# A change to a kernel

A Trainium2 kernel in Tile. Each change is traced through the code before it is run; then its result is given, and at the end why.

## The inputs

From the reference program:

~~~python
D_MODEL = 1024
BATCH = 1
SEQ = 256
DEPTH = 2
N_MIXERS = 2
N_META = 16
D_FF = 2816
CONV_WIDTH = 3
HEAD_DIM = 64
V_DIM = 2 * HEAD_DIM
N_HEADS = D_MODEL // (2 * HEAD_DIM)
ROT_DIM = HEAD_DIM // 4
ROPE_THETA = 500000.0
Q_BLOCK = 128
FRONT_PAD = Q_BLOCK - N_META
N_CONV_LAYERS = (DEPTH + N_MIXERS - 1) // N_MIXERS
N_ATTN_LAYERS = DEPTH // N_MIXERS
NORM_EPS = 1e-6
SUBLN_EPS = 1e-5
NEG_INF = -1e30
HGRN_HEADS = 4
HGRN_KEY = 128
HGRN_VAL = 128
HGRN_KW = HGRN_HEADS * HGRN_KEY
HGRN_VW = HGRN_HEADS * HGRN_VAL
HGRN_CHUNK = 64
POOL_WINDOWS = (2, 4, 8, 16)
POOL_GROUP = 128
POOL_WIDTH = POOL_GROUP * len(POOL_WINDOWS)
FOX_HEADS = 16
FOX_HEAD_DIM = 64
FOX_WIDTH = FOX_HEADS * FOX_HEAD_DIM
FOX_BLOCK = 128
EVEN_IN = 2 * HGRN_KW + 2 * HGRN_VW + 2 * POOL_WIDTH
EVEN_MIX = HGRN_VW + POOL_WIDTH
ODD_IN = 4 * FOX_WIDTH + FOX_HEADS
N_EVEN = (DEPTH + 1) // 2
N_ODD = DEPTH // 2
EPS = 1e-6
_drawn_inputs = setup_inputs
def setup_inputs(seed=0):
    out = dict(first_inputs(seed))
    for name, value in second_inputs(seed + 1).items():
        if name != "x":
            out[name + "_2"] = value
    return out
def setup_inputs(seed=0):
    import zlib
    import numpy as np
    out = dict(_drawn_inputs(seed))
    spreads = {}
    factors = {'attn_subln_g': 4.893,
     'ln_ffn2': 3.231,
     'norm_g_2': 5.641,
     'ada_b_2': 5.787,
     'hgrn_lb_2': 8.0,
     'hgrn_onorm_g_2': 8.0,
     'pool_scale_2': 8.0,
     'fox_b_f_2': 4.202,
     'fox_qnorm_g_2': 8.0,
     'fox_knorm_g_2': 8.0}
    for name, (base, spread) in spreads.items():
        noise = np.random.default_rng([zlib.crc32(name.encode()), seed]).standard_normal(out[name].shape)
        drawn = base * np.exp(spread * noise) if base else spread * noise
        out[name] = __import__('jax').numpy.asarray(drawn.astype(out[name].dtype))
    for name, factor in factors.items():
        out[name] = (out[name] * factor).astype(out[name].dtype)
    return out
~~~

## The kernel

This version passes the check below. Parts that the changes do not touch are left out, as marked.

~~~python
import math
from collections import deque
from contextlib import ExitStack
import numpy as np
import concourse.bass as bass
import concourse.tile as tile
from concourse import mybir
F32 = mybir.dt.float32
F32R = mybir.dt.float32r
BF16 = mybir.dt.bfloat16
U32 = mybir.dt.uint32
AF = mybir.ActivationFunctionType
ARS = AF.Abs_reciprocal_sqrt
ALU = mybir.AluOpType
AX = mybir.AxisListType
P = 128
D = 1024
KT = D // P
NMETA = 16
T = 272
TX = 256
DFF = 2816
FT = DFF // P
SUB = 16
UNIT = 8
NCHUNK = 201
NUNIT = 401
NH = 6
NL = 5
ROW = 320
XCOL, HCOL = 16, 0
WARM_SUMS, WARM_NORM, WARM_START = 4, 14, 24
LAMBDA_INIT = 0.8 - 0.6 * math.exp(-0.3)
LEVELS = (1, 2, 4, 8, 16, 32, 64)
WINDOWS = (2, 4, 8, 16)
class Cols:
    def __init__(self):
        self.at, self.n = {}, 0
    def add(self, name, n):
        self.at[name] = (self.n, self.n + n)
        self.n += n
CV = Cols()
# ... lines 43 to 61 left out
CT = Cols()
# ... lines 63 to 70 left out
    def put(name, v):
        c, o = (CT, t) if name in CT.at else (CT2, t2)
        a, b = c.at[name]
        o[: v.shape[0], a:b] = v.reshape(v.shape[0], -1)
# ... lines 75 to 93 left out
        same = p[:, None] // (2 * m) == p[None, :] // (2 * m)
# ... lines 95 to 100 left out
class Weights:
    def __init__(self, nc, pool, src):
        self.nc, self.pool, self.src = nc, pool, src
        self.plan = []
        self.raw, self.h, self.l = {}, {}, {}
        self.c = self.hn = self.ln = 0
    def load(self, parts=(SUB,), between=None):
        t = self.pool.tile([P, SUB * P], F32, tag="raw", name=f"raw{self.c}", bufs=3)
        a = 0
        for n in parts:
            b = a + n * P
            self.nc.sync.dma_start(out=t[:, a:b], in_=self.src[self.c, :, a:b])
            a = b
            if between and (f := between.pop(0)):
                f()
        self.raw[self.c] = t
        self.c += 1
    def chunk(self, c):
        while self.c <= min(c + 1, NCHUNK - 1):
            self.load()
        return self.raw[c]
    def part(self, u):
        w = UNIT * P
        return self.chunk(u // 2)[:, (u % 2) * w : (u % 2 + 1) * w]
    def split(self, uh, ul):
        while self.hn <= min(uh, NUNIT - 1):
            u, self.hn = self.hn, self.hn + 1
            r = self.part(u)
            self.h[u] = self.pool.tile([P, UNIT * P], F32R, tag="wh", name=f"wh{u}", bufs=NH)
            self.nc.scalar.copy(self.h[u], r)
        while self.ln <= min(ul, NUNIT - 1):
            u, self.ln = self.ln, self.ln + 1
            r = self.part(u)
            self.l[u] = self.pool.tile([P, UNIT * P], F32R, tag="wl", name=f"wl{u}", bufs=NL)
            self.nc.vector.tensor_tensor(out=self.l[u], in0=r, in1=self.h[u].bitcast(F32), op=ALU.subtract)
    def ahead(self):
        u = (len(self.plan) - 1) // UNIT
        self.split(u + NH - 1, u + NL - 1)
    def half(self, a):
        if a == 0:
            self.h[0] = self.pool.tile([P, UNIT * P], F32R, tag="wh", name="wh0", bufs=NH)
            self.l[0] = self.pool.tile([P, UNIT * P], F32R, tag="wl", name="wl0", bufs=NL)
            self.hn = self.ln = 1
        s = slice(a * UNIT * P // 2, (a + 1) * UNIT * P // 2)
        r = self.part(0)[:, s]
        self.nc.scalar.copy(self.h[0][:, s], r)
        self.nc.vector.tensor_tensor(out=self.l[0][:, s], in0=r, in1=self.h[0][:, s].bitcast(F32), op=ALU.subtract)
    def take(self, key):
        i = len(self.plan)
        self.plan.append(key)
        u, s = divmod(i, UNIT)
        if s == 0 and u > 0:
            self.split(u + NH - 2, u + NL - 2)
        return self.h[u][:, s * P : (s + 1) * P], self.l[u][:, s * P : (s + 1) * P]
def build(tc, nc, ap, stop=99):
    V, A, G, PE, S = nc.vector, nc.scalar, nc.gpsimd, nc.tensor, nc.sync
    mult, add, sub = ALU.mult, ALU.add, ALU.subtract
    def stt(out, a, s, b, op0, op1, **k):
        V.scalar_tensor_tensor(out=out, in0=a, scalar=s, in1=b, op0=op0, op1=op1, **k)
    def tt(e, out, a, b, op):
        e.tensor_tensor(out=out, in0=a, in1=b, op=op)
    def ts(e, out, a, s1, op0, s2=None, op1=None):
        if op1 is None:
            e.tensor_scalar(out=out, in0=a, scalar1=s1, scalar2=None, op0=op0)
        else:
            e.tensor_scalar(out=out, in0=a, scalar1=s1, scalar2=s2, op0=op0, op1=op1)
    sets = {AF.Silu: "silu_and_others", AF.Sigmoid: "sigmoid_and_others", AF.Exp: "natural_log_exp_and_others", AF.Ln: "natural_log_exp_and_others", ARS: "abs_reciprocal_sqrt_and_small"}
    loaded = [None]
    def table(f):
        if f in sets and loaded[0] != sets[f]:
            loaded[0] = sets[f]
            A.preload_act_table_set(sets[f])
    def act(out, a, f, **k):
        table(f)
        A.activation(out=out, in_=a, func=f, **k)
    glob = tc.tile_pool(name="glob", bufs=1)
    psp = tc.tile_pool(name="psum", bufs=4, space=bass.MemoryType.PSUM)
    with glob as gp, psp as ps, tc.tile_pool(name="tmp", bufs=2) as tp, tc.manual_schedule():
        def acc(tag="acc"):
            return ps.tile([P, 512], F32, tag=tag, name=tag)
        block1 = ExitStack()
        bp = block1.enter_context(tc.tile_pool(name="block1", bufs=1))
        def tmp(tag, n=T, dt=F32, bufs=2, pool=None):
            return (pool or tp).tile([P, n], dt, tag=tag, name=tag, bufs=bufs)
        cv = gp.tile([P, CV.n], F32, name="cv")
        ct = gp.tile([P, CT.n], F32, name="ct")
        H = gp.tile([P, KT, T], F32, name="H")
        xparts = [gp.tile([P, KT * ROW], F32R, name=n) for n in ("xh", "xl")]
        def rows(t, a, n, w=ROW):
            return t.rearrange("p (k t) -> p k t", t=w)[:, :, a : a + n]
        xh = xl = None
        def place_x(n):
            nonlocal xh, xl
            if n == T:
                xh, xl = (rows(t, XCOL, T) for t in xparts)
            else:
                xh, xl = (t[:, XCOL : XCOL + KT * n].rearrange("p (k t) -> p k t", t=n) for t in xparts)
        place_x(T)
        fs = bp.tile([P, KT, T], F32, name="fs")
        W = Weights(nc, gp, ap["wst"])
# ... lines 201 to 208 left out
        def cvc(name, j=0, n=1):
            a = CV.at[name][0] + j
            return cv[:, a : a + n]
        def ctc(name, a=0, n=None):
            lo, hi = CT.at[name]
            return ct[:, lo + a : (hi if n is None else lo + a + n)]
        ones, ident = ctc("ones"), ctc("ident")
        V.memset(ones, 1.0)
        sm = gp.tile([P, 16], F32, name="sm")
# ... lines 218 to 222 left out
        half = gp.tile([P, 4 * KT], F32, name="half")
        for n, (i, w) in enumerate(((0, "ffn1"), (0, "ffn2"), (1, "ffn1"), (1, "ffn2"))):
            ts(V, half[:, n * KT : (n + 1) * KT], cvc(f"{w}{i}1", 0, KT), 0.5, mult)
        mod = gp.tile([P, 2, 24], F32, name="mod")
        idle = gp.tile([P, 256], BF16, name="idle")
        G.memset(idle, 0.0)
        def warm(n):
            if n:
                p = acc("m")
                for _ in range(n):
                    PE.matmul(p[:, :256], idle[:, :P], idle, start=True, stop=True)
        def mm3(out, w, a, b, start, stop):
            PE.matmul(out, w[0], a, start=start, stop=False)
            PE.matmul(out, w[0], b, start=False, stop=False)
            PE.matmul(out, w[1], a, start=False, stop=stop)
        def ada(dp):
            cond = dp.tile([P, D], F32, name="cond")
# ... lines 240 to 244 left out
            def load(i):
                if i < len(steps):
                    raws[i] = dp.tile([P, D], F32, tag="aw", name="aw", bufs=2)
                    S.dma_start(out=raws[i], in_=ap["ada"][steps[i]])
# ... lines 249 to 261 left out
        identb, trib = gp.tile([P, P], BF16, name="identb"), gp.tile([P, P], BF16, name="trib")
        lam, lt = gp.tile([P, 4], F32, name="lam"), tmp("bt", bufs=3)[:, :64]
        lbt = gp.tile([P, 6, 4], F32, name="lbt")
# ... lines 265 to 288 left out
        def root(out, src, dim, epscol, direct):
            if direct:
                act(out, src, ARS, scale=1.0 / dim, bias=epscol)
            else:
                act(out, src, AF.Ln, scale=1.0 / dim, bias=epscol)
                act(out, out, AF.Exp, scale=-0.5)
# ... lines 295 to 311 left out
        def rstd(*a, **k):
            g = rstd_stages(*a, **k)
            while True:
                try:
                    next(g)
                except StopIteration as e:
                    return e.value
        class Stats:
            def __init__(self, n):
                self.n, self.k, self.last = n, 0, None
                self.sacc = tmp("sacc")[:, :n]
            def add(self, src, last=False):
                if self.k == 0:
                    act(self.sacc, src, AF.Square)
                else:
                    sq = tmp("sq", bufs=3)[:, : self.n]
                    act(sq, src, AF.Square)
                    if last:
                        self.last = sq
                    else:
                        tt(G, self.sacc, self.sacc, sq, add)
                self.k += 1
            def sums(self):
                pm = acc("m")[:, : self.n]
                PE.matmul(pm, ones, self.sacc, start=True, stop=self.last is None)
                if self.last is not None:
                    PE.matmul(pm, ones, self.last, start=False, stop=True)
                return pm
        def post_tile(st, p, k, tok, gpost):
            st.add(p, k == KT - 1)
            act(fs[:, k, tok], p, AF.Copy, scale=gpost[:, k : k + 1])
# ... lines 343 to 369 left out
            def update(k):
                h = H[:, k, tok]
                if st is not None:
                    t = tmp("bt", bufs=3)[:, :n]
                    stt(t, fs[:, k, tok], -16.0, r, mult, mult)
                    tt(V, h, h, t, add)
                return h
            def low(k):
                if first and k == 0:
                    tt(G, xl[:, 0, dst], x0, xh[:, 0, dst].bitcast(F32), sub)
                else:
                    stt(xl[:, k, dst], H[:, k, tok], gpre[:, k : k + 1], xh[:, k, dst].bitcast(F32), mult, sub)
# ... lines 382 to 396 left out
            def final():
                if not last and not prologue:
                    low(KT - 1)
                if first:
                    pre.add(update(0))
# ... lines 402 to 409 left out
        def pre_rstd(pre, n, direct=False):
            return rstd(pre.sums(), n, D, 1e-6, eps6, tag="rpre", direct=direct)
        active = []
        def slot():
            for g in list(active):
                if next(g, 1) == 1:
                    active.remove(g)
        def dense(keys, rhs, n, tag="acc"):
            p = acc(tag)[:, :n]
            for k, key in enumerate(keys):
                a, b = rhs(k)
                mm3(p, W.take(key), a, b, k == 0, k == len(keys) - 1)
                if k == 3 and active:
                    slot()
            return p
# ... lines 425 to 427 left out
            order = order or list(range(nk))
            for i, k in enumerate(order):
                a, b = rhs(k)
                if i < early:
                    ws = [W.take(keys[k]) for keys in keysets]
                    for part in range(2):
                        for p, w in zip(pl, ws):
                            PE.matmul(p, w[part], a, start=part == 0 and i == 0, stop=False)
                    for p, w in zip(pl, ws):
                        PE.matmul(p, w[0], b, start=False, stop=False)
                else:
                    for p, keys in zip(pl, keysets):
                        mm3(p, W.take(keys[k]), a, b, False, i == nk - 1)
                if feed:
                    feed.pop(0)()
                if active:
                    slot()
            return pl
        def xrhs(tok):
            return lambda k: (xh[:, k, tok], xl[:, k, tok])
        def ready_rhs(oh, ol, ready):
            def rhs(k):
                while k not in ready:
                    slot()
                return oh[:, k], ol[:, k]
            return rhs
        side = deque()
        def side_step():
            if side:
                try:
                    next(side[0])
                except StopIteration:
                    side.popleft()
        def ffn(i, name, tok, pre, gpost, between=None):
            n = tok.stop - tok.start
            with tc.tile_pool(name="ffn", bufs=1) as fp:
                w = n if n == TX else ROW
                hh, hl = (rows(fp.tile([P, FT * w], F32R, name=m), HCOL, n, w) for m in ("hh", "hl"))
                gu = lambda half, j: [(f"{name}_w_gu", i, k, half * FT + j) for k in range(KT)]
                x = xrhs(tok if n == T else slice(0, n))
                state = {}
                r = None
                def part1(j, pg, pu):
                    t1 = tmp("f1", pool=bp)[:, :n]
                    tt(V, t1, pg, r, mult)
                    s = tmp("f2", pool=bp)[:, :n]
                    act(s, t1, AF.Silu)
                    tt(G, s, s, r, mult)
                    state[j] = (s, pu)
                def part2(j):
                    s, pu = state.pop(j)
                    hid = tmp("f3", pool=bp)[:, :n]
                    tt(V, hid, s, pu, mult)
                    act(hh[:, j], hid, AF.Copy)
                    tt(V, hl[:, j], hid, hh[:, j].bitcast(F32), sub)
                def norm():
                    nonlocal r
                    r = pre_rstd(pre, n, True)
                steps = lambda j: side_step() if i or name == "ffn2" or j >= 8 else None
                first = dense_group([gu(h, j) for j in range(3) for h in range(2)], x, n, tags=("acc", "m") * 3, early=3)
                norm()
                pg3 = dense(gu(0, 3), x, n)
                part1(0, *first[0:2])
                pg4 = dense(gu(0, 4), x, n)
                part1(1, *first[2:4])
                part2(0)
                pu = dense(gu(1, 3), x, n, "m")
                part1(2, *first[4:6])
                part2(1)
                part1(3, pg3, pu)
                part2(2)
                pu = dense(gu(1, 4), x, n, "m")
                part1(4, pg4, pu)
                part2(3)
                for j in range(5, FT):
                    pg = dense(gu(0, j), x, n)
                    steps(j)
                    pu = dense(gu(1, j), x, n, "m")
                    part1(j, pg, pu)
                    part2(j - 1)
                    if j < 8:
                        steps(j)
                if between is None:
                    table(ARS)
                part2(FT - 1)
                st = Stats(n)
                for m in range(KT):
                    if m == 1 and between:
                        between()
                        table(ARS)
                    p = dense([(f"{name}_w_down", i, k, m) for k in range(FT)], lambda k: (hh[:, k], hl[:, k]), n)
                    if m == KT - 1:
                        W.ahead()
                    post_tile(st, p, m, tok, gpost)
                    if m < KT - 1:
                        side_step()
                return st
        def out_proj(wname, rhs, n, finish, order=None, mid=None, ahead=True, tags=("acc",) * 4):
            keys = lambda m: [(wname, 0, k, m) for k in range(KT)]
            for m, p in enumerate(dense_group([keys(m) for m in range(4)], rhs, n, order, tags)):
                finish(m, p)
            for m in range(4, KT):
                p = dense(keys(m), rhs, n)
                if m == KT - 2 and mid:
                    table(mid)
                if m == KT - 1 and ahead:
                    W.ahead()
                finish(m, p)
        def conv(pre):
            tok = slice(0, T)
            with tc.tile_pool(name="conv", bufs=1) as cp:
                oh, ol = (rows(cp.tile([P, KT * ROW], F32R, name=m), 0, T) for m in ("oh", "ol"))
                ub = [cp.tile([P, T + 2], F32, name=f"ub{j}") for j in range(2)]
                for u in ub:
                    G.memset(u[:, 0:2], 0.0)
                x = xrhs(tok)
                keys = lambda part, j: [("conv_w_in", 0, k, part * KT + j) for k in range(KT)]
                def evac(j, pb, pc, px):
                    t1 = tmp("f1", pool=bp)
                    tt(V, t1, pc, r, mult)
                    t2 = tmp("f2", pool=bp)
                    tt(V, t2, t1, px, mult)
                    u = ub[j % 2]
                    tt(G, u[:, 2:], t2, r, mult)
                    br = tmp("f3", pool=bp)
                    tt(V, br, pb, r, mult)
                    yield
                    y = tmp("cy", pool=cp)
                    ts(V, y, u[:, 2:], cvc("convw2", j), mult)
                    stt(y, u[:, 1 : T + 1], cvc("convw1", j), y, mult, add)
                    stt(y, u[:, 0:T], cvc("convw0", j), y, mult, add)
                    m = tmp("cm", pool=cp)
                    tt(G, m, br, y, mult)
                    yield
                    yield
                    act(oh[:, j], m, AF.Copy)
                    yield
                    tt(V, ol[:, j], m, oh[:, j].bitcast(F32), sub)
                def start(*a):
                    g = evac(*a)
                    next(g)
                    active.append(g)
                r = None
                def norm():
                    nonlocal r
                    r = pre_rstd(pre, T, True)
                first = dense_group([keys(part, j) for j in range(2) for part in range(3)], x, T, tags=("acc", "acc", "m", "acc", "m", "m"), early=3)
                norm()
                for j in range(2, KT):
                    pb = dense(keys(0, j), x, T)
                    slot()
                    if j == 2:
                        start(0, *first[:3])
                    pc = dense(keys(1, j), x, T, "m")
                    slot()
                    if j == 2:
                        side_step()
                        start(1, *first[3:])
                    px = dense(keys(2, j), x, T, "m")
                    side_step()
                    start(j, pb, pc, px)
                st = Stats(T)
                out_proj("conv_w_out", lambda k: (oh[:, k], ol[:, k]), T, lambda m, p: post_tile(st, p, m, tok, cvc("mix01", 0, KT)), tags=("acc", "acc", "acc", "m"))
                return st
        def diff_attention(pre):
            full, tok = slice(0, T), slice(NMETA, T)
            with tc.tile_pool(name="attn", bufs=1) as cp:
                oh = cp.tile([P, KT, TX], F32R, name="aoh")
                ol = cp.tile([P, KT, TX], F32R, name="aol")
                C = cp.tile([P, T], F32, name="ropec")
                Sn = cp.tile([P, T], F32, name="ropes")
                swap = [i + 8 if i < 8 else i - 8 if i < 16 else i for i in range(32)]
                def raw(p, n, tag):
                    t = cp.tile([P, n], F32, tag=tag + "0", name=tag + "0", bufs=2)
                    act(t, p, AF.Copy)
                    return t
                qz = [[cp.tile([P, TX], F32, name=f"qz{b}{c}") for c in range(2)] for b in range(2)]
                am2 = [cp.tile([P, 2 * P], F32, name=f"atm{b}") for b in range(3)]
                vm2 = [cp.tile([P, P], F32, name=f"vtm{b}") for b in range(3)]
                for b in range(2):
                    G.memset(qz[b][0][64:], 0.0)
                    G.memset(qz[b][1][:64], 0.0)
                for t in am2 + vm2:
                    G.memset(t, 0.0)
                def rope(t, tk, n, tag, e=G, halves=None):
                    sh = tmp("sh", pool=cp)[:, :n]
                    V.stream_shuffle(out=sh, in_=t, mask=swap)
                    out = cp.tile([P, n], F32, tag=tag + "2", name=tag + "2", bufs=2)
                    tt(e, out, t, C[:, tk], mult)
                    tt(e, sh, sh, Sn[:, tk], mult)
                    if halves:
                        for c in range(2):
                            d = slice(64 * c, 64 * c + 64)
                            tt(e, halves[c][d], out[d], sh[d], add)
                        return halves
                    tt(e, out, out, sh, add)
                    return out
                vts = {}
                def values(h, v):
                    yield
                    if h == 0:
                        yield
                        yield
                    pv = acc("m")
                    PE.transpose(pv[:, 0:P], v[:, 16:144], ident)
                    PE.transpose(pv[:, P : 2 * P], v[:, 144:272], ident)
                    PE.transpose(pv[:16, 2 * P : 3 * P], v[:, 0:16], ident)
                    vt = cp.tile([P, 2 * P], F32, tag="vt", name="vt", bufs=3)
                    act(vt, pv[:, : 2 * P], AF.Copy)
                    act(vm2[h % 3][:16], pv[:16, 2 * P : 3 * P], AF.Copy)
                    if h < KT - 2:
                        yield
                    vts[h] = vt
                ks = {}
                def key(h, k0):
                    yield
                    ks[h] = rope(k0, full, T, "k")
                def head(h, q0):
                    fast = h == KT - 1
                    if h < KT - 1:
                        yield
                    q, k = rope(q0, tok, TX, "q", V if h == 0 else G, qz[h % 2]), ks.pop(h)
                    for _ in range(5 if 0 < h < KT - 1 else 4):
                        yield
                    scs = [acc("m"), acc("m")]
                    ex0 = cp.tile([P, 2, 144], F32, tag="ex0", name="ex0", bufs=2)
                    ex1 = cp.tile([P, 2, T], F32, tag="ex1", name="ex1", bufs=2)
                    st4 = cp.tile([P, 12], F32, tag="st4", name="st4", bufs=2)
                    views = []
                    for tl in range(2):
                        for c in range(2):
                            nk = 144 + 128 * tl
                            sc = scs[c][:, tl * 144 : tl * 144 + nk]
                            PE.matmul(sc, q[c][:, tl * P : (tl + 1) * P], k[:, :nk], start=True, stop=False)
                            PE.matmul(sc[:, nk - P : nk], identb, trib, start=False, stop=True)
                            views.append((tl, c, sc))
                    for i, (tl, c, sc) in enumerate(views):
                        V.tensor_reduce(out=st4[:, i : i + 1], in_=sc, axis=AX.X, op=ALU.max, negate=True)
                    ts(V, st4[:, 0:4], st4[:, 0:4], 0.125, mult)
                    if not fast:
                        yield
                    for i, (tl, c, sc) in enumerate(views):
                        act((ex0 if tl == 0 else ex1)[:, c], sc, AF.Exp, bias=st4[:, i : i + 1], scale=0.125, accum_out=st4[:, 4 + i : 5 + i])
                    if not fast:
                        yield
                    V.reciprocal(out=st4[:, 8:12], in_=st4[:, 4:8])
                    ab = []
                    for tl, ex in ((0, ex0), (1, ex1)):
                        tt(V, st4[:, 9 + 2 * tl : 10 + 2 * tl], st4[:, 9 + 2 * tl : 10 + 2 * tl], nlam, mult)
                        ts(V, ex[:, 0], ex[:, 0], st4[:, 8 + 2 * tl : 9 + 2 * tl], mult)
                        stt(ex[:, 0], ex[:, 1], st4[:, 9 + 2 * tl : 10 + 2 * tl], ex[:, 0], mult, add)
                        ab.append(ex[:, 0])
                    yield
                    yield
                    yield
                    if h < KT - 2:
                        yield
                    pa, pb = acc("m"), acc("m")
                    for tl in range(2):
                        PE.transpose(pa[:, tl * P : (tl + 1) * P], ab[tl][:, 16:144], ident)
                        PE.transpose(pb[:16, tl * P : (tl + 1) * P], ab[tl][:, 0:16], ident)
                    PE.transpose(pa[:, 2 * P : 3 * P], ab[1][:, 144:272], ident)
                    at = cp.tile([P, 3 * P], F32, tag="at", name="at", bufs=3)
                    am = am2[h % 3]
                    act(at, pa[:, : 3 * P], AF.Copy)
                    act(am[:16], pb[:16, : 2 * P], AF.Copy)
                    yield
                    if h < KT - 2:
                        yield
                    while h not in vts:
                        yield
                    vt = vts[h]
                    po = acc("m")[:, :TX]
                    PE.matmul(po, vt[:, 0:P], at[:, 0:TX], start=True, stop=False)
                    PE.matmul(po, vm2[h % 3], am, start=False, stop=False)
                    PE.matmul(po[:, P:], vt[:, P : 2 * P], at[:, TX:], start=False, stop=True)
                    sq = cp.tile([P, TX], F32, tag="osq", name="osq", bufs=1)
                    act(sq, po, AF.Square)
                    o = cp.tile([P, TX], F32, tag="o", name="o", bufs=2)
                    act(o, po, AF.Copy)
                    yield
                    pn = acc("m")[:, :TX]
                    PE.matmul(pn, ones, sq, start=True, stop=True)
                    if fast:
                        rn = rstd(pn, TX, P, 1e-5, eps5)
                    else:
                        rn = rstd(pn, TX, P, 1e-5, eps5, newton=G)
                        yield
                        if h < KT - 2:
                            yield
                    stt(o, o, sg, rn, mult, mult)
                    act(oh[:, h], o, AF.Copy)
                    if not fast:
                        yield
                    tt(V, ol[:, h], o, oh[:, h].bitcast(F32), sub)
                    ready.add(h)
                ready = set()
                x = xrhs(full)
                xq = xrhs(tok)
                keys = lambda part, j: [("attn_w_qkv", 0, k, part * KT + j) for k in range(KT)]
                def value(h, p):
                    v = cp.tile([P, T], F32, tag="v", name="v", bufs=2)
                    tt(V, v, p, r, mult)
                    active.append(values(h, v))
                r = None
                def norm():
                    nonlocal r
                    r = pre_rstd(pre, T)
                pk, p0, pk1, p1 = dense_group([keys(1, 0), keys(0, 0), keys(1, 1), keys(0, 1)], x, T)
                norm()
                q0, k0 = raw(p0[:, NMETA:], TX, "q"), raw(pk, T, "k")
                k1 = raw(pk1, T, "k")
                q1 = raw(p1[:, NMETA:], TX, "q")
                pv = dense(keys(2, 0), x, T, "m")
                tt(V, C, ctc("ropeC"), r, mult)
                tt(V, Sn, ctc("ropeS"), r, mult)
                ks[0] = rope(k0, full, T, "k")
                active.append(head(0, q0))
                active.append(key(1, k1))
                value(0, pv)
                slot()
                active.append(head(1, q1))
                for h in range(2, KT):
                    active.append(key(h, raw(dense(keys(1, h), x, T), T, "k")))
                    slot()
                    q1 = raw(dense(keys(0, h), xq, TX), TX, "q")
                    slot()
                    active.append(head(h, q1))
                    if h < KT - 3:
                        pv = dense(keys(2, h - 1), x, T)
                        value(h - 1, pv)
                for h in range(KT - 3 - 1, KT):
                    pv = dense(keys(2, h), x, T)
                    slot()
                    value(h, pv)
                st = Stats(TX)
                out_proj("attn_w_o", ready_rhs(oh, ol, ready), TX, lambda m, p: post_tile(st, p, m, tok, cvc("mix11", 0, KT)), mid=ARS, tags=("acc", "acc", "acc", "m"))
                assert not active
                return st
        tok2, cols2, N2 = slice(NMETA, T), slice(2, 2 + TX), 2 + TX
        x2 = lambda k: (xh[:, k, :N2], xl[:, k, :N2])
        A2 = gp.tile([P, 2, KT], F32, name="A2")
        sh2 = gp.tile([P, KT, 2], F32, name="sh2")
        def modulation(l):
            stt(A2[:, l], mod[:, l, KT : 2 * KT], 1.0, cvc(f"ng{l}", 0, KT), add, mult)
            V.tensor_copy(sh2, mod[:, l, :KT].unsqueeze(2).to_broadcast([P, KT, 2]))
            act(xh[:, :, 0:2], sh2, AF.Copy)
            tt(V, xl[:, :, 0:2], sh2, xh[:, :, 0:2].bitcast(F32), sub)
        evp = [None]
        def scaled(p, r):
            cc = tmp("cc", 1, bufs=6)
            V.tensor_copy(cc, p[:, 0:1])
            t = tmp("ev", TX, bufs=3, pool=evp[0])
            tt(V, t, p[:, cols2], r, mult)
            return t, cc
        def evac(p, r, use):
            t, cc = scaled(p, r)
            def later():
                yield
                use(t, cc)
            g = later()
            next(g)
            active.append(g)
        def even_mixer(pre):
            with tc.tile_pool(name="even", bufs=1) as cp:
                evp[0] = cp
                inner = ExitStack()
                hp = inner.enter_context(tc.tile_pool(name="hgrn", bufs=1))
                new = lambda name, *shape, dt=F32, **k: cp.tile([P, *shape], dt, name=name, **k)
                newh = lambda name, *shape, dt=F32, **k: hp.tile([P, *shape], dt, name=name, **k)
                lev = newh("lev", len(LEVELS), P)
                cnt = new("cnt", 4, TX)
                pw = new("pw", 4, P)
                a, b = CT2.at["lev"]
                S.dma_start(out=lev, in_=ap["ctab2"][:, a:b])
                a, b = CT2.at["cnt"]
                S.dma_start(out=cnt, in_=ap["ctab2"][:, a:b])
                S.dma_start(out=pw, in_=ap["poolw"])
                both = new("eo", 32 + 2 * KT * TX, dt=F32R)[:, 32:].rearrange("p (s k t) -> p s k t", s=2, t=TX)
                oh, ol = both[:, 0], both[:, 1]
                ready = set()
                sga, sgb = new("sga", 4, TX), new("sgb", 4, TX)
                cum, q = newh("cum", 4, TX), newh("hq", 4, TX)
                ck = newh("ck", 4, TX)
                vt = new("hvt", 4, 2, P)
                pm = new("hpm", 4, 2, P)
                pc = new("hpc", 4, P)
                pads = [new(f"pad{i}", 16 + TX) for i in range(4)]
                for t in pads:
                    G.memset(t[:, :16], 0.0)
                pads = [pads[:3], [pads[3]] + pads[1:3]]
                reset = newh("reset", 4 * TX, tag="hx", bufs=4)
                kk = newh("kk", 4, TX, tag="hx", bufs=4)
                G.memset(reset, 1.0)
                G.memset(reset.rearrange("p (c t) -> p c t", t=64)[:, :, 0:1], 0.0)
                keys = lambda j: [("even_w_in_2", 0, k, j) for k in range(KT)]
                flat = lambda t: t.rearrange("p h t -> p (h t)")
                done = {"diagonal": 0, "q": 0, "levels": 0, "v": 0, "norms": 0}
                silu, raw = set(), []
                def split_o(k, o):
                    act(oh[:, k], o, AF.Copy)
                    yield
                    tt(V, ol[:, k], o, oh[:, k].bitcast(F32), sub)
                    ready.add(k)
                def pooled(j, pads, e):
                    yield
                    w, a = 1, 0
                    while w < WINDOWS[j]:
                        b = 1 if a != 1 else 2
                        tt(e, pads[b][:, 16:], pads[a][:, 16:], pads[a][:, 16 - w : 16 - w + TX], add)
                        a, w = b, 2 * w
                    t = new("pl", TX, tag="pl", bufs=4)
                    tt(e, t, pads[a][:, 16:], cnt[:, j], mult)
                    tt(e, t, t, pads[0][:, 16:], sub)
                    for _ in range(4):
                        yield
                    while (5, j) not in silu:
                        yield
                    pp = acc("m")[:, :TX]
                    PE.matmul(pp, pw[:, j], t, start=True, stop=True)
                    yield
                    stt(t, pp, cvc("pscale", j), sgb[:, j], mult, mult)
                    yield
                    yield from split_o(4 + j, t)
                cumf = flat(cum)
                todo = (1, 2, 4, 8, 16, 32, 64, 128)
                def gates():
                    yield
                    for h in range(4):
                        act(cum[:, h], cum[:, h], AF.Identity, scale=oml[:, h : h + 1], bias=lb[:, h : h + 1])
                    ts(V, cum, cum, 2.0**-63, ALU.max, 1.0, ALU.min)
                    yield
                    ts(V, kk, cum, -1.0, mult, 1.0, add)
                    act(cum, cum, AF.Ln)
                    act(ck, kk, AF.Ln, bias=least)
                    yield
                    V.tensor_tensor_scan(out=cumf, data0=reset, data1=cumf, initial=0.0, op0=mult, op1=add)
                    tt(V, ck, cum, ck, sub)
                    yield
                    for i, m in enumerate(todo):
                        while i - done["levels"] >= 4 or i == 3 and not done["diagonal"]:
                            yield
                        active.append(level(m))
                        if i == 0:
                            active.append(diagonal())
                        yield
                    while done["levels"] < len(todo) or done["v"] < 4:
                        yield
                    inner.close()
                    hp2 = inner.enter_context(tc.tile_pool(name="hgrn_out", bufs=1))
                    for h in (0, 2):
                        active.append(heads(h, hp2))
                        yield
                def level(m):
                    x = newh("hx", 4, TX, tag="hx", bufs=4)
                    v4 = lambda t: t.rearrange("p h (b two m) -> p (h b) two m", two=2, m=m)
                    if m <= 32:
                        c, k, xv = v4(cum), v4(ck), v4(x)
# ... lines 886 to 933 left out
                def scores(hh, a, b):
                    p = acc("m")
                    for i in range(4):
                        h, s = 2 * hh + i // 2, slice(i % 2 * P, (i % 2 + 1) * P)
                        PE.matmul(p[:, i * P : (i + 1) * P], a[:, h, s], b[:, h, s], start=True, stop=True)
                    return pm[:, 2 * hh : 2 * hh + 2].rearrange("p h c t -> p (h c) t"), p.rearrange("p (i t) -> p i t", t=P)
                def diagonal():
                    while done["q"] < 4:
                        yield
                    for _ in range(4):
                        yield
                    for hh in range(2):
                        out, pv = scores(hh, kk, q)
                        tt(V, out, pv, ident.unsqueeze(1).to_broadcast([P, 4, P]), mult)
                    done["diagonal"] = 1
                def values(h, it):
                    yield
                    yield
                    pt = acc("m")
                    for c in range(2):
                        PE.transpose(pt[:, c * P : (c + 1) * P], it[:, c * P : (c + 1) * P], ident)
                    act(vt[:, h].rearrange("p c t -> p (c t)"), pt[:, :TX], AF.Copy)
                    done["v"] += 1
                def gating():
                    while raw:
                        part, h = raw.pop(0)
                        t = (sga if part == 3 else sgb)[:, h]
                        act(t, t, AF.Silu)
                        silu.add((part, h))
                        yield
                def heads(h0, hp2):
# ... lines 965 to 970 left out
                    sq = hp2.tile([P, 2 * TX], F32, tag="hsq", name="hsq", bufs=2)
                    act(sq, po, AF.Square)
                    o = hp2.tile([P, 2 * TX], F32, tag="ho", name="ho", bufs=2)
# ... lines 974 to 1013 left out
                def norm():
                    nonlocal r
                    r = pre_rstd(pre, TX, True)
# ... lines 1017 to 1029 left out
                def low(m):
                    stt(xl[:, m, cols2], H[:, m, tok2], A2[:, 1, m : m + 1], xh[:, m, cols2].bitcast(F32), mult, sub)
                def finish(m, p):
                    table(AF.Ln)
                    h = H[:, m, tok2]
                    stt(h, p, mod[:, 0, 2 * KT + m : 2 * KT + m + 1], h, mult, add)
                    if stop > 6:
                        g = A2[:, 1, m : m + 1]
                        if m:
                            low(m - 1)
                        act(xh[:, m, cols2], h, AF.Copy, scale=g)
                        pre.add(h)
                        if m == KT - 1:
                            low(m)
# ... lines 1044 to 1047 left out
        def odd_mixer(pre):
            with tc.tile_pool(name="odd", bufs=1) as cp:
                evp[0] = cp
                new = lambda name, *shape, dt=F32, **k: cp.tile([P, *shape], dt, name=name, **k)
# ... lines 1052 to 1061 left out
                row = lambda name, n=TX, dt=F32: cp.tile([16, n], dt, name=name)
# ... lines 1063 to 1065 left out
                nc2 = cp.tile([P, 384], F32R, name="nc2")
# ... lines 1067 to 1108 left out
                def values(j, v):
                    yield
                    pt = acc("m")
                    for c in range(2):
                        PE.transpose(pt[:, c * P : (c + 1) * P], v[:, c * P : (c + 1) * P], ident)
                    vt = new("fvt", 2, P, tag="fvt", bufs=3)
                    act(vt.rearrange("p c t -> p (c t)"), pt[:, :TX], AF.Copy)
                    yield
                    vts[j] = vt
# ... lines 1118 to 1209 left out
                def value(j):
                    def use(t, cc):
                        v = new("fv", TX, tag="fv", bufs=2)
                        act(v, t, AF.Identity, bias=cc)
                        active.append(values(j, v))
                    evac(dense(keys(2 * KT + j), x2, N2), r, use)
                    slot()
# ... lines 1217 to 1219 left out
                    def use(t, cc, part, qk=qk, sq=sq):
                        act(sq[:, part], t, AF.Square, bias=cc)
                        act(qk[:, part], t, AF.Identity, bias=cc)
# ... lines 1223 to 1229 left out
                def finish(m, p):
                    h = H[:, m, tok2]
                    stt(h, p, mod[:, 1, 2 * KT + m : 2 * KT + m + 1], h, mult, add)
                    S.dma_start(out=ap["out"][:, m], in_=h)
# ... lines 1234 to 1285 left out
    def put(name, v):
        a, b = CV.at[name]
        cvec[: v.shape[0], a:b] = v
# ... lines 1289 to 1317 left out
def pack_weights(x, plan):
    names = sorted({(k[0], k[1]) for k in plan})
    tiles = {}
    for n, i in names:
        w = np.asarray(x[n])[i]
        if w.shape[1] % P:
            w = np.pad(w, ((0, 0), (0, P - w.shape[1] % P)))
        tiles[n, i] = w.reshape(w.shape[0] // P, P, w.shape[1] // P, P)
    wst = np.zeros((NCHUNK, P, SUB, P), np.float32)
    for i, (n, l, k, m) in enumerate(plan):
        wst[i // SUB, :, i % SUB] = tiles[n, l][k, :, m]
    return wst.reshape(NCHUNK, P, SUB * P)
def program(stop=99):
    import concourse.bacc as bacc
    nc = bacc.Bacc("TRN2", target_bir_lowering=False, num_devices=1)
    shapes = {
        "xT": (P, KT, T),
        "cvec": (P, CV.n),
        "ctab": (P, CT.n - P),
        "ctab2": (P, CT2.n),
        "ada": (2, 24, P, D),
        "crep": (P, D),
        "poolw": (P, 4, P),
        "wst": (NCHUNK, P, SUB * P),
    }
    ap = {n: nc.dram_tensor(n, s, F32, kind="ExternalInput").ap() for n, s in shapes.items()}
    ap["out"] = nc.dram_tensor("out", (P, KT, TX), F32, kind="ExternalOutput").ap()
    with tile.TileContext(nc) as tc:
        plan = build(tc, nc, ap, stop)
    return nc, plan
def kernel(**inputs):
    from concourse.bass_utils import run_bass_kernel_spmd
    nc, plan = program()
    arrays = pack_inputs(inputs)
    arrays["wst"] = pack_weights(inputs, plan)
    r = run_bass_kernel_spmd(nc, [arrays], core_ids=[0])
    o = r.results[0]["out"]
    return np.ascontiguousarray(o.transpose(2, 1, 0).reshape(1, TX, D))
~~~

## The check

Each version is built for the chip and then run in the instruction-level simulator with its race detector on. The run must end, and the outputs must be finite and agree with the reference within bounds. A version can fail by a data race, a semaphore race, a deadlock, NaN or inf, wrong values, a read of memory that it has not written, or a refusal by the build. The simulator fills memory that was never written with NaN and refuses most reads of bytes that still belong to an earlier tile. Tile gives a tile its slot at its first write; tiles of one tag take their slots in the order in which the code first writes them, while other ready work may be reordered; a deadlock over slots is found when the kernel is built.

## Change 1, to the kernel above

~~~diff
--- before.py
+++ after.py
@@ -625,8 +625,9 @@
                 vts = {}
                 def values(h, v):
                     yield
+                    if h < KT - 2:
+                        yield
                     if h == 0:
-                        yield
                         yield
                     pv = acc("m")
                     PE.transpose(pv[:, 0:P], v[:, 16:144], ident)
@@ -682,7 +683,7 @@
                     yield
                     if h < KT - 2:
                         yield
-                    pa, pb = acc("m"), acc("m")
+                    pa, pb = acc("m"), acc()
                     for tl in range(2):
                         PE.transpose(pa[:, tl * P : (tl + 1) * P], ab[tl][:, 16:144], ident)
                         PE.transpose(pb[:16, tl * P : (tl + 1) * P], ab[tl][:, 0:16], ident)
~~~

### Trace

1. Hunks, in order.
   - `values(h, v)`: the yields before the transposes become 3 for h=0 (as before), 2 for h=1..5 (was 1) and 1 for h=6,7 (as before). This moves the first write of `vt` (3 slots), the rewrite of `vm2[h % 3]`, and the moment `vts[h]` appears.
   - `head`: `pb` moves from PSUM tag "m" to tag "acc". Each tag has 4 banks.

2. Is there always an "acc" bank for `pb`? Slot calls are numbered from the first `slot()` after `value(0, pv)`. Loop trips h=2,3,4 use 5 slots each (2-6, 7-11, 12-16). Trips 5,6,7 use 4 each (17-28). The last loop uses 2 per trip (29-36).
   - `head(h)` is appended after slots 0, 1, 5, 10, 15, 20, 24, 28.
   - The `pa, pb` segments fall on slots 12, 14, 18, 23, 28, 33, 36, 36.
   - Worst is slot 36, the bare `slot()` with `pv` of `dense(keys(2, 7))` still unread: pv + pb6 + pb7 = 3 of 4.
   - Each pb is read at once by `act(am[:16], pb[:16, : 2 * P], AF.Copy)`. `out_proj` takes its three acc tiles later. Closed.

3. Is `pb` legal in its new bank? It has the same [P, 512] F32 shape, and only the 16 written rows are read. The Trainium skill's PSUM page makes `first_mm` clear the whole 2 KiB bank per quadrant. `pb` is its own tile and so its own bank, so the open dense group's bits stay intact.

4. When do the values appear? `values(h)` is appended after slots 6, 11, 16 for h=1,2,3, and after 30, 32, 34, 36 for h=4..7.
   - h=1: transposes at 9, `vts` at 10. Head 1 needs it at 16.
   - h=4: transposes at 33, `vts[4]` at 34 (was 33).
   - h=5: transposes at 35, `vts[5]` at 36 (was 35).
   - h=6: both at 36. h=7: both at 38.

5. Do `v`, `vt` and the masks survive? `v` has 2 slots: v4 is transposed at 33, before value 6 writes after 34. v5 is transposed at 35, before value 7 writes after 36. `vt` never has more than two live. `vm2[1]` is rewritten by values(7) at 38, after head 4 reads it at 35. `am2[1]` is rewritten by head 7 at 36, also after 35. The margin is one slot, but it holds.

6. When do the late heads reach `po`? Heads stand before their `values` in `active`, so a head sees `vts[h]` one slot later.
   - Head 4 arrives at 30 and waits: `po` at 35 (was 34).
   - Head 5 arrives at 35: `po` at 37 (was 36).
   - Head 6 has 11 yields up to `pa`, so 24+12=36, then `po` at 37 (unchanged).
   - Head 7: `po` at 39.

7. Does tag "o" (bufs=2) hold? `o` is first written by `act(o, po, AF.Copy)` and last read by `tt(V, ol[:, h], o, ...)`.
   - Head 4: o4 written at 35, `pn` at 36, yields, then `stt(o, ...)` and `act(oh[:, h], o, AF.Copy)` at 38, subtraction at 39.
   - Head 5: o5 written at 37, its `act(oh...)` at 40.
   - Head 6: o6 written at 37, right after head 5.
   So o6 is the third live tile. It must wait until o4 or o5 is free.

8. Did the earlier version have the same overlap? There o4 was written at 34 and `act(oh[:, 4], o)` fell on 37. Head 4 comes before head 6 in the list, so that copy preceded o6 on ScalarE. Only the VectorE subtraction of slot 38 was outstanding, first in that slot's list, and it needed nothing behind o6. That wait could be met.

9. And now? ScalarE order is sq5, o5, sq6, o6 (slot 37), then oh4 (slot 38). The copy into o6 waits for o4's release, which needs the oh4 copy behind it on the same engine. The Trainium skill's PSUM page calls the ScalarE queue strict FIFO. o5 does not help, as its oh copy is later still. The chain is closed.

10. Does `osq` (bufs=1) stop it earlier? sq6 waits for head 5's `PE.matmul(pn, ones, sq, ...)` at slot 38. That needs only sq5, a free m bank and ready `oh[:, 1]`, so PE reaches it. The cycle is at o6.

11. `dense_group` and `rstd_stages` are partly left out. The printed loop calls `slot()` once per k, and `rstd` drains its stages inline, so neither changes the count. Code order on ScalarE rests on `tc.manual_schedule()`; free reordering could lift oh4 ahead of o6, which is the remaining doubt.

12. Weighing: the `pb` move is harmless. The extra yield delays head 4 by one slot, putting its oh copy behind head 6's third `o` tile. The forecast is a slot deadlock found when the kernel is built, on every schedule that keeps code order.

Verdict before the run: it deadlocks (chance of passing: 10 in 100).

### Result

The version deadlocked.

~~~text
DeadlockException: Deadlock detected!
Tile raw132_10166 (needed by I-10167, InstDMACopy from kernel.py::112) is waiting for a slot of tag 'raw' of pool 'glob' (bufs=3); all of that tag's slots are held by raw129_9778, raw130_9954, raw131_10092.
Tile o_9986 (needed by I-9987, InstActivation from kernel.py::175) is waiting for a slot of tag 'o' (without tag= or offset=, a tile's tag is its name) of pool 'attn' (bufs=2); all of that tag's slots are held by o_9886, o_9978.
Tile m_10028 (needed by I-10029, InstMatmult from kernel.py::633) is waiting for a slot of tag 'm' (without tag= or offset=, a tile's tag is its name) of pool 'psum' (bufs=4); all of that tag's slots are held by m_10002, m_10015, m_9953, m_9980.
If the tiles on a line above must be live at the same time, raise bufs= for their tag or give some of them another tag.
  line 1351, in kernel: nc, plan = program()
  line 1346, in program: with tile.TileContext(nc) as tc:
~~~

## Trying a fix

Steps 7 and 9 found it: `o_9986` is head 6's copy, while `o_9886` (head 4) and `o_9978` (head 5) hold both slots. `m_10028` waits behind it, and so does `raw132`. The added yield for h=4 set it off; a third `o` slot keeps it.

~~~diff
--- before.py
+++ after.py
@@ -705,5 +705,5 @@
                     sq = cp.tile([P, TX], F32, tag="osq", name="osq", bufs=1)
                     act(sq, po, AF.Square)
-                    o = cp.tile([P, TX], F32, tag="o", name="o", bufs=2)
+                    o = cp.tile([P, TX], F32, tag="o", name="o", bufs=3)
                     act(o, po, AF.Copy)
                     yield
~~~

With three slots, o6 is written beside o4 and o5, so ScalarE reaches head 4's copy. o7 at slot 39 needs only head 4's subtraction, earlier in that slot. The last values transpose then gets head 6's `po` bank. The slot costs 256 fp32, 1 KiB per partition, in `attn`; left-out tiles hide the exact total, but the printed `attn` tiles add up to about 58 KiB, so it likely fits. Chance of passing: 89 in 100.

The patched version passed the check.

The pass confirms that the wait for a slot of "o" was the fault and that no other deadlock lay behind it; the patched version was not run on a chip. The patch cures the fault, keeps both hunks whole, and gives up 1 KiB per partition. The forecast's "about 58 KiB" is too high: the printed `attn` tiles came to about 56 KiB before the patch and 57 KiB after it. Neither hunk was run alone.

## Why change 1 failed

The deciding rule comes from the code and the message: a slot wait must not depend on a later instruction of the same in-order engine. Before the change, head 4's `oh` copy came at 37, ahead of head 6's `o` in the same slot. That order protected the kernel with its two slots.

On a chip. The build stops while the instructions are being ordered, so no program exists and nothing reaches a chip.

The trace in hindsight. The forecast was right, and by the real cause. Steps 7 to 9 decided it, and they hold on a recount of the slots.

The result settles the doubt in step 11 about reordering. It also bears out step 10, since the message lists "o" and not "osq", and step 2, since no "acc" tile is waiting. Steps 7 to 9 leaned on the partly unseen `dense_group` for one `slot()` per k. The patched version passes with the new bank for `pb` at every head and with the added yields, so neither is a fault once "o" has a third slot.

To carry over. When a yield is added to a producer coroutine that others poll, recount the slot at which each consumer writes its tiles, above all in the tail where later heads have fewer yields. For each tag, check that nothing on which the release of the tile to be freed depends, directly or through other engines, stands behind the new first write on an engine kept in code order. A reader on another engine may stand later in the code, as head 4's VectorE subtraction at slot 38 did before the change, as long as it needs nothing behind that write.
